# A change to a kernel

A Trainium2 kernel in raw Bass. Each change is traced through the code before it is run; then its result is given, and at the end why.

## The inputs

From the reference program:

~~~python
D_MODEL = 1024
BATCH = 1
SEQ = 256
DEPTH = 1
GRID_W = 64
CTX_LEN = 256
HEAD_DIM = 64
N_Q_HEADS = 8
N_KV_HEADS = 2
Q_PER_KV = N_Q_HEADS // N_KV_HEADS
ATTN_WIDTH = N_Q_HEADS * HEAD_DIM
KV_WIDTH = N_KV_HEADS * HEAD_DIM
WINDOW = 128
BLOCK = 128
ROPE_BASE = 10000.0
ROPE_PAIRS = HEAD_DIM // 4
CONV_WIDTH = D_MODEL // 2
CONV_K = 3
PEER_HEADS = 8
PEER_KEY_DIM = 256
PEER_N_KEYS = 128
PEER_N_EXPERTS = PEER_N_KEYS * PEER_N_KEYS
PEER_TOPK = 16
PEER_CHUNK = 128
N_MOD = 6
EPS = 1e-6
NEG_INF = -1e30
PROJ_SIZES = (ATTN_WIDTH, KV_WIDTH, KV_WIDTH, CONV_WIDTH, CONV_WIDTH, CONV_WIDTH, D_MODEL, D_MODEL)
PROJ_WIDTH = sum(PROJ_SIZES)
PROJ_SPLITS = tuple(int(s) for s in np.cumsum(PROJ_SIZES)[:-1])
KV_START = ATTN_WIDTH
KV_END = ATTN_WIDTH + 2 * KV_WIDTH
DEPTH_2 = 2
N_HEADS = 16
N_KV_HEADS_2 = 4
ROT_DIM = HEAD_DIM // 4
ROPE_THETA = 500000.0
MOBA_BLOCK = 256
MOBA_TOPK = 3
MOBA_QCHUNK = 32
D_FF = 2816
CONV_W = 3
N_A = DEPTH_2 // 2
N_B = DEPTH_2 - N_A
def setup_inputs(seed=0):
    out = dict(first_inputs(seed))
    for name, value in second_inputs(seed + 1).items():
        if name != "x":
            out[name + "_2"] = value
    return out
def setup_inputs(seed=0):
    import zlib
    import numpy as np
    out = dict(_drawn_inputs(seed))
    spreads = {}
    factors = {'attn_sink': 8.0,
     'attn_norm_2': 8.0,
     'kv_norm_2': 8.0,
     'sinks_b_2': 61.225,
     'ffn_norm_2': 4.712,
     'conv_b_2': 8.0,
     'final_norm_2': 8.316}
    for name, (base, spread) in spreads.items():
        noise = np.random.default_rng([zlib.crc32(name.encode()), seed]).standard_normal(out[name].shape)
        drawn = base * np.exp(spread * noise) if base else spread * noise
        out[name] = jnp.asarray(drawn.astype(out[name].dtype))
    for name, factor in factors.items():
        out[name] = (out[name] * factor).astype(out[name].dtype)
    return out
~~~

## The kernel

This version passes the check below. Parts that the changes do not touch are left out, as marked.

~~~python
from contextlib import ExitStack
import numpy as np
import concourse.bass as bass
from concourse import mybir
F32 = mybir.dt.float32
F32R = mybir.dt.float32r
U32 = mybir.dt.uint32
I32 = mybir.dt.int32
ALU = mybir.AluOpType
ACT = mybir.ActivationFunctionType
AX = mybir.AxisListType
P = 128
T = 256
TB = T // P
D = 1024
KT = D // P
# ... lines 17 to 42 left out
CHUNK = 2048
WIDE = 256
ROWS = TB * CHOSEN
PAIR = 2 * D
RING = 8 + TB
DIAGS = 3
PAIRS = 8 * TOPK + 8
GROUPS = TB * PEER_HEADS
LEAD = 2
EARLY_HEADS = LEAD + 1
HALF_AT, OTHER_AT, KEYS_AT = 1, 5, 9
KEPT_HEADS = {5: 5, 6: 6, 7: 7}
RING_JOINS = {TOPK * (h - LEAD): (place, h) for h, place in KEPT_HEADS.items()}
def ring_places():
    free, places, before, last = [0, 1, 2, 8, 9, 3, 4], [], [], {}
    for n in range(ROWS):
        if n in RING_JOINS:
            free.insert(0, RING_JOINS[n][0])
        place = free.pop(0)
        free.append(place)
        places.append(place)
        before.append(last.get(place))
        last[place] = n
    turns = [places[:n].count(place) for n, place in enumerate(places)]
    return places, before, turns
ROW_PLACE, ROW_BEFORE, ROW_TURN = ring_places()
TURN_ROW = CHOSEN + 7
BEFORE_ROWS, SECOND_AT = 9, 8
LAST_ROWS = ROWS - 6
C_IDENT = 0
C_ONES = C_IDENT + P
C_MEAN = C_ONES + P
C_FREQ = C_MEAN + P
C_EPS = C_FREQ + 1
C_IOTA = C_EPS + 1
C_QUADS = C_IOTA + TOPK
C_EARLY = C_QUADS + 14
C_ROT1 = C_EARLY
C_ROT2 = C_ROT1 + P
C_DUP = C_ROT2 + P
C_COS = C_DUP + 2 * P
# ... lines 84 to 90 stand in the diff
V_N2 = V_N1 + KT
V_FINAL1 = V_N2 + KT
V_CONV1 = V_FINAL1 + KT
V_KVN = V_CONV1 + CONV_W * CONV_TILES
V_FINAL2 = V_KVN + KT
V_ATTN = P
V_FFN = V_ATTN + LAYERS * KT
V_CONVB = V_FFN + LAYERS * KT
V_CONVW = 2 * P
V_END = V_CONVW + LAYERS * CONV_W * 2 * FF_TILES
def shape_constants():
    c = np.zeros((P, C_END), np.float32)
    c[:, C_IDENT:C_IDENT + P] = np.eye(P)
    for m in range(P):
        d, base = m % HD, m - m % HD
        quarter, half = HD // 4, HD // 2
        first = (d % half) < quarter
        c[base + (d + quarter if first else d - quarter), C_ROT1 + m] = -1.0 if first else 1.0
        if d < 8:
            c[base + d + 8, C_ROT2 + m] = -1.0
        elif d < 16:
            c[base + d - 8, C_ROT2 + m] = 1.0
        for g in range(2):
            c[g * HD + d, C_DUP + g * P + m] = 1.0
        pair = d % quarter
        freq = np.float32(10000.0) ** (np.float32(-pair) / np.float32(quarter))
        t = np.arange(T)
        where = (t // 64 if d < half else t % 64).astype(np.float32)
        ang = (where * np.float32(freq)).astype(np.float32)
        c[m, C_COS:C_COS + T] = np.cos(ang.astype(np.float64))
        c[m, C_SIN:C_SIN + T] = np.sin(ang.astype(np.float64))
        if d < 16:
            c[m, C_FREQ] = np.float32(500000.0) ** (np.float32(-2 * (d % 8)) / np.float32(16))
    c[:, C_ONES:C_ONES + P] = 1.0
    c[:, C_MEAN:C_MEAN + P] = 1.0 / D
    c[:, C_EPS] = EPS
    q, k = np.arange(P)[:, None], np.arange(P)[None, :]
    low, up, strict = (np.where(v, 0.0, NEG) for v in (k <= q, k >= q, k > q))
    for n, m in ((1, low), (4, up), (8, strict), (9, low)):
        c[:, C_MASK + n * P:C_MASK + (n + 1) * P] = m
    c[:, C_IOTA:C_IOTA + TOPK] = np.arange(TOPK)
# ... lines 132 to 137 left out
        self.before = 0
# ... lines 139 to 152 left out
def build(nc, a, out):
    ctx = ExitStack()
    with ctx:
# ... lines 156 to 159 left out
        const = sb("const", [P, C_END])
# ... lines 161 to 169 left out
        sb("align", [P, ALIGN])
        gain1 = sb("gain1", [P, 3, KT])
# ... lines 172 to 182 left out
        _, c_high, c_low = over(("before_c", [P, 40 * T], F32), ("c_high", [P, KT, T], F32R),
                                ("c_low", [P, KT, T], F32R))
        _, f_high, f_low = over(("before_f", [P, 44 * T], F32), ("f_high", [P, KT, T], F32R),
                                ("f_low", [P, KT, T], F32R))
        arena = sb("arena", [P, 64 * T])
        xT = sb("xT", [P, KT, T])
        hT = sb("hT", [P, KT, T])
        cT = sb("cT", [P, KT, T])
        a_high, a_low = over(("a_high", [P, KT, T], F32R), ("a_low", [P, KT, T], F32R))
# ... lines 192 to 223 left out
        banks = ctx.enter_context(nc.psum_tensor("banks", [P, 8, 512], F32))
        def region(tiles, at):
            return arena[:, at:at + tiles * T].rearrange("p (k t) -> p k t", k=tiles)
# ... lines 227 to 247 left out
        dot_tiles = [region(4, 56 * T), region(4, 60 * T), hT[:, 0:4, :], hT[:, 4:8, :]]
# ... lines 249 to 257 left out
        peer_acc = hT[:, :, :].rearrange("p (b k) t -> p b (k t)", b=TB)
        ident = const[:, C_IDENT:C_IDENT + P]
        ones = const[:, C_ONES:C_ONES + P]
        averaging = const[:, C_MEAN:C_MEAN + P]
        ident_in, const_in = sem("ident_in"), sem("const_in")
# ... lines 263 to 278 left out
        csil_clear, shift_ready = sem("csil_clear"), sem("shift_ready")
        scaled, h_ready = sem("scaled"), sem("h_ready")
# ... lines 281 to 325 left out
        def mask(first, blocks):
            return const[:, C_MASK + first * P:C_MASK + (first + blocks) * P]
# ... lines 328 to 332 left out
        def attention_plan(which):
            heads, each = ((HEADS_1, 2), (HEADS_2, 4), (HEADS_2, 4))[which]
            plan = dict(groups=[], which=which, high=a_high, low=a_low)
# ... lines 336 to 341 left out
            for half, qb, first in order:
# ... lines 343 to 348 left out
                g["bank"] = 6 + qb
# ... lines 350 to 358 left out
            def number_quads(g):
                g["quads"] = []
                for _ in range(len(g["heads"]) * g["blocks"] // 4):
# ... lines 362 to 379 left out
        for g in every_group:
            done = [f["finish"] for f in every_group if f["last"] and f["n"] < g["n"] and f["bank"] == g["bank"]]
# ... lines 382 to 391 left out
        def normed(norm, tiles=KT):
            return norm * KT // 2 + (tiles + 1) // 2
# ... lines 394 to 402 left out
        def add(src, used, kts=KT, split=True):
# ... lines 404 to 406 left out
            c = dict(src=src, used=used, slot=slot, kts=kts, landed=16 * (fills[slot] + 1))
# ... lines 408 to 424 left out
        for l in range(LAYERS):
# ... lines 426 to 431 left out
            proj2_chunks.append([add(src, (proj2_made, done + i + 1)) for i, src in enumerate(srcs)])
# ... lines 433 to 460 left out
        def _(sp):
            held = [None] * SLOTS
            def load(slot, src, used):
                if held[slot] is not None:
                    sp.wait_ge(*held[slot])
                sp.dma_start(wring[:, slot, :], src).then_inc(landed[slot], 16)
# ... lines 467 to 469 left out
            sp.dma_start(xT[:, :, :].rearrange("p k t -> p (k t)"), a["x"]).then_inc(x_in, 16)
            at = 0
            for n, i in enumerate(MOD_ORDER):
                if n == KT // 2:
                    load(chunks[at]["slot"], chunks[at]["src"], chunks[at]["used"])
                    at += 1
                load_mod(i)
            load(chunks[at]["slot"], chunks[at]["src"], chunks[at]["used"])
            at += 1
            sp.dma_start(cT[:, :, :].rearrange("p k t -> p (k t)"), a["ctx"]).then_inc(ctx_in, 16)
            load(chunks[at]["slot"], chunks[at]["src"], chunks[at]["used"])
            at += 1
            sp.dma_start(c_row, a["c_rows"]).then_inc(c_row_in, 16)
            sp.dma_start(const[:, C_EARLY:], a["const"][:, C_EARLY:]).then_inc(const_in, 16)
            for l in range(LAYERS + 1):
                while at < len(chunks):
# ... lines 486 to 497 left out
                    load(c["slot"], c["src"], c["used"])
# ... lines 499 to 526 left out
        def _(pe):
            high_low = ((a_high, a_low), (c_high, c_low), (f_high, f_low))
            def passes(dst, w, x, k, first, last, w_moves=False):
                (wh, wl), (xh, xl) = w, x
                for n, (l, r) in enumerate(((wh, xh), (wh, xl), (wl, xh))):
                    if w_moves:
                        l, r = r, l
                    mm = nc.tensor.matmul(dst, l(k), r(k), start=first and n == 0, stop=last and n == 2)
                return mm
            def tile_pair(bank, c, operand, coming=None, only=(0, 1), columns=0):
                for j in only:
# ... lines 538 to 544 left out
                    for k in range(c["kts"]):
                        if coming is not None and j == only[0] and k % 2 == 0:
                            pe.wait_ge(coming[0], coming[1] + k // 2 + 1)
                        mm = passes(banks[:, bank, j * T:(j + 1) * T],
# ... lines 549 to 552 left out
            def plain_tile(bank, h, rhs, j, coming=False):
# ... lines 554 to 560 left out
                for k in range(KT):
                    if coming:
                        pe.wait_ge(shifted, k + 1)
                    mm = nc.tensor.matmul(banks[:, bank, j * T:(j + 1) * T], w[:, k, j * P:(j + 1) * P],
                                          rhs[:, k, :], start=(k == 0), stop=(k == KT - 1))
                return mm
            def token_major(dst, c, operand, tb, lo, width):
                for k in range(KT):
                    mm = passes(dst, tuple((lambda k, t=t: t[:, c["slot"], :].rearrange("p (k n) -> p k n", k=KT)
# ... lines 570 to 574 left out
            def norm_sum(src=hT):
                nonlocal norms
                for k in range(KT):
                    if k % 2 == 0:
                        pe.wait_ge(norm_squares, (norms * KT + k) // 2 + 1)
                    mm = nc.tensor.matmul(norm_bank(norms), averaging, src[:, k, :], start=(k == 0),
                                          stop=(k == KT - 1))
                mm.then_inc(norm_sums, 1)
                norms += 1
            def norm_sum_added(src=hT):
# ... lines 585 to 589 left out
                for k in range(2):
                    mm = nc.tensor.matmul(norm_bank(norms), averaging, src[:, k, :], start=(k == 0), stop=(k == 1))
                mm.then_inc(norm_sums, 1)
                norms += 1
            def scale_columns(which):
                pe.wait_ge(scale_ready, which + 1)
                for b in range(TB):
                    mm = nc.tensor.matmul(banks[:, 7, b:b + 1], rstd[0:1, 0, b * P:(b + 1) * P], ones[0:1, 0:1],
                                          start=True, stop=True)
                mm.then_inc(rcol_made, 1)
            def mod_chunk(p):
                pe.wait_ge(mod_in[MOD_ORDER[p]], 16)
                if p >= 2:
                    pe.wait_ge(mod_row_read, p - 1)
                for k in range(KT):
                    quad = slice(k % QUADS * QUAD, (k % QUADS + 1) * QUAD)
                    mm = nc.tensor.matmul(banks[quad, 2 + p % 2, 0:WIDE], csil[:, k, :], mod_early[MOD_ORDER[p]][:, k, :],
                                          start=(k < QUADS), stop=(k >= KT - QUADS))
                mm.then_inc(mod_rows, 1)
            def mod_turn(p):
                pe.wait_ge(mod_row_read, p + 1)
                if p > KT // 2:
                    pe.wait_ge(shift_ready, max(1, p - KT // 2 - 1))
                for j in range(2):
                    t = 2 * MOD_ORDER[p] + j
                    mm = nc.tensor.matmul(banks[:, mod_bank(p), 2 * t:2 * t + 2], mod_row[:, p % 2, j * P:(j + 1) * P],
                                          const[:, C_QUADS:C_QUADS + 2], start=True, stop=True)
                mm.then_inc(mod_made, 1)
            def first_projection(g):
                c = in_chunks[1]
                for j in range(2):
                    if g == 0:
                        pe.wait_ge(w_split, 2 * c["split"] + j + 1)
                    if j == 0:
                        pe.wait_ge(h_ready, normed(0, 2 * g + 2))
                    wh, wl = (t[:, c["slot"], :].rearrange("p (k n) -> p k n", k=KT)[:, :, j * P:(j + 1) * P]
                              for t in (whigh, wlow))
                    for k in (2 * g, 2 * g + 1):
                        for n, (w, x) in enumerate(((wh, a_high), (wh, a_low), (wl, a_high))):
                            mm = nc.tensor.matmul(banks[:, 0, j * T:(j + 1) * T], w[:, k, :], x[:, k, :],
                                                  start=(k == 0 and j == 0 and n == 0), stop=(k == KT - 1 and n == 2),
# ... lines 631 to 646 stand in the diff
                if p > KT // 2:
                    first_projection(p - KT // 2 - 1)
            first_projection(3)
            def key_value(j, half):
                c = in_chunks[0]
                wh, wl = (t[:, c["slot"], :].rearrange("p (k n) -> p k n", k=KT)[:, :, half * P:(half + 1) * P]
                          for t in (whigh, wlow))
                pe.wait_ge(w_split, 2 * c["split"] + half + 1)
                for k in range(KT):
                    if k % 2 == 0 and half == 0:
                        pe.wait_ge(h_ready, normed(j, k + 2))
                    mm = passes(banks[:, 3 + 3 * half, j * T:(j + 1) * T], (lambda k: wh[:, k, :], lambda k: wl[:, k, :]),
                                (lambda k: high_low[j][0][:, k, :], lambda k: high_low[j][1][:, k, :]), k, k == 0,
                                k == KT - 1)
                if j == 1:
                    mm.then_inc(kv_made, 1)
            def score(plan, g):
                n = g["n"]
                if n >= 1:
                    pe.wait_ge(score_read, n)
                if plan["which"] > 0:
                    pe.wait_ge(roped2, (None, 5, 10)[plan["which"]] + g["first"] // 4)
                width = g["blocks"] * P
                each = len(g["heads"]) // 2
                for j, h in enumerate(g["heads"]):
                    base = (h % 2) * HD
                    at = (j % each) * width
                    mm = nc.tensor.matmul(banks[:, 2 + j // each, at:at + width],
                                          plan["q"][base:base + HD, h // 2, g["qb"] * P:(g["qb"] + 1) * P],
                                          plan["k"](h)[base:base + HD, 0:width], start=True, stop=True)
                mm.then_inc(score_made, 1)
            def bank_of(quad):
                if quad >= 2:
                    pe.wait_ge(quad_copied, quad - 1)
                return 4 + quad % 2
            def turn_probs(g):
                if g is plans[1]["groups"][0] or g is plans[2]["groups"][0]:
                    pe.wait_ge(roped2, 7 if g is plans[1]["groups"][0] else 11)
                for n, (quad, _e) in enumerate(g["quads"]):
                    bank = bank_of(quad)
                    for b in range(4):
# ... lines 688 to 690 left out
                        mm = nc.tensor.transpose(banks[:, bank, b * P:(b + 1) * P],
                                                 scores[:, g["n"] % 2, at * P:(at + 1) * P], ident)
                    mm.then_inc(quad_turned, 1)
            def weigh(plan, g):
# ... lines 695 to 700 left out
                for n, (quad, e) in enumerate(g["quads"]):
                    pe.wait_ge(quad_copied, quad + 1)
                    for b in range(4):
# ... lines 704 to 706 left out
                        mm = nc.tensor.matmul(banks[:, g["bank"], (h % 8) * HD:(h % 8 + 1) * HD],
# ... lines 708 to 711 left out
            def turn_heads(g):
                pe.wait_ge(o_scaled, g["finish"] + 1)
                bank = bank_of(g["finish_quad"])
                for t in range(4):
                    mm = nc.tensor.transpose(banks[:, bank, t * P:(t + 1) * P], tmp[:, g["qb"], t * P:(t + 1) * P],
# ... lines 717 to 728 left out
            def wo_rows(l, i, only=(0, 1)):
# ... lines 730 to 735 left out
                def product(t, kk, w):
                    at, k = slice(t * P, (t + 1) * P), 2 * i + kk
                    for n, (w, x) in enumerate(((w[0], a_high), (w[0], a_low), (w[1], a_high))):
# ... lines 739 to 755 left out
            for slot in range(plan["slots"]):
# ... lines 757 to 769 left out
                if slot == 6:
                    pe.wait_ge(kv_read, 2)
                    nc.tensor.matmul(banks[:, 3, 0:T], const[:, C_ROT1:C_ROT1 + P], kraw[:, 0:T], start=True,
                                     stop=True).then_inc(rot_made, 1)
                    pe.wait_ge(proj_read, 2)
                    for g in range(2):
                        nc.tensor.matmul(banks[:, 5 + g, :], const[:, C_ROT1:C_ROT1 + P],
                                         q1[:, 2 * g:2 * g + 2, :].rearrange("p k t -> p (k t)"), start=True,
                                         stop=True).then_inc(rot_made, 1)
                if slot == 8:
                    pe.wait_ge(roped, 1)
                    for g in range(2):
                        nc.tensor.matmul(banks[:, 3 + g, :], const[:, C_DUP + g * P:C_DUP + (g + 1) * P], kraw,
# ... lines 783 to 810 left out
            norm_sum(x_squares)
# ... lines 812 to 823 left out
            def turn_h2(g):
                if g >= 2:
                    pe.wait_ge(h2_read, g - 1)
                for j in range(4):
                    kt = 4 * (g % 2) + j
                    mm = nc.tensor.transpose(banks[:, 6 + g % 2, j * P:(j + 1) * P],
                                             hT[:, kt, (g // 2) * P:(g // 2 + 1) * P], ident)
                mm.then_inc(h2_turned, 1)
            def query_half(h, j):
                if h >= 2 and j == 0:
                    pe.wait_ge(pq_read, h - 1)
                mm = plain_tile(h % 2, h, hT, j, coming=h == 0 and j == 0)
# ... lines 836 to 894 left out
            for l in range(LAYERS):
                pending = []
                def rotate():
# ... lines 898 to 906 left out
                    nc.tensor.matmul(banks[:, rot_bank(r), :], const[:, C_ROT2:C_ROT2 + P], raw[:, r % 2, :],
# ... lines 908 to 939 left out
                for slot in range(plan["slots"]):
# ... lines 941 to 949 left out
                    if l == 1 and slot == 5:
                        pe.wait_ge(roped2, 9)
                        for kv in range(KV_HEADS_2):
                            nc.tensor.matmul(banks[:, 6 + kv // 2, (kv % 2) * T:(kv % 2 + 1) * T],
                                             const[:, C_DUP + (kv % 2) * P:C_DUP + (kv % 2 + 1) * P], k2[:, kv // 2, :],
# ... lines 955 to 1015 left out
                def x_by_rows():
                    for b in range(TB):
                        for k in range(KT):
                            nc.tensor.matmul(banks[:, 2 * b + k // 4, (k % 4) * P:(k % 4 + 1) * P],
                                             xT[:, k, b * P:(b + 1) * P], ident, start=(k % 4 == 0), stop=False,
# ... lines 1021 to 1057 left out
        def _(act):
            act.dma_start(vcol[:, 0:P], a["vectors"][:, 0:P]).then_inc(vec_in, 16)
            act.dma_start(const[:, 0:C_EARLY], a["const"][:, 0:C_EARLY]).then_inc(ident_in, 16)
# ... lines 1061 to 1063 left out
            def copy(dst, src):
                return nc.scalar.activation(dst, src, ACT.Copy)
# ... lines 1066 to 1075 left out
                c = next(split_next, None)
                if c is not None:
                    round_weights(c["slot"], c["kts"], c["landed"])
            norms = 0
            def square(src, ready, count, step=1, dst=hT):
                nonlocal norms
                if norms >= 1:
                    act.wait_ge(norm_sums, norms)
                for g in range(4):
                    act.wait_ge(ready, count + (g + 1) * step)
                    nc.scalar.activation(dst[:, 2 * g:2 * g + 2, :], src[:, 2 * g:2 * g + 2, :],
                                         ACT.Square).then_inc(norm_squares, 1)
                norms += 1
            def sqrt(norm):
                act.wait_ge(norm_sums, norm + 1)
                nc.scalar.activation(root[:, norm % 2, :], norm_bank(norm), ACT.Sqrt,
                                     bias=const[:, C_EPS:C_EPS + 1]).then_inc(norm_root, 1)
            def square_x(norm):
                square(xT, x_part, 0, dst=x_squares)
                sqrt(norm)
            def round_gained(part, gain, high, groups=range(4)):
                for g in groups:
                    act.wait_ge(x_part, part + g + 1)
                    for k in (2 * g, 2 * g + 1):
                        ins = nc.scalar.activation(high[:, k, :], xT[:, k, :], ACT.Copy, scale=gain[:, k:k + 1])
                    ins.then_inc(h_rounded, 1)
            def columns_out(which):
                act.wait_ge(rcol_made, which + 1)
                copy(rcol, banks[:, 7, 0:TB]).then_inc(rcol_read, 1)
            def rows_out(i):
                act.wait_ge(mod_rows, i + 1)
                if i >= 2:
                    act.wait_ge(mod_made, i - 1)
                copy(mod_row[:, i % 2, :], banks[:, 2 + i % 2, 0:WIDE]).then_inc(mod_row_read, 1)
            def round_shifted(k2, group, which, src, high):
                for k in (2 * k2, 2 * k2 + 1):
                    ins = nc.scalar.activation(high[:, k, :], src[:, k, :], ACT.Identity,
                                               bias=mod[:, group * KT + k, which:which + 1])
                ins.then_inc(h_rounded, 1)
            act.wait_ge(vec_in, 16)
            act.wait_ge(csil_clear, 1)
# ... lines 1117 to 1136 stand in the diff
            sqrt(1)
            for g in range(4):
                act.wait_ge(scaled, KT + 2 * g + 2)
                round_shifted(g, 0, 1, cT, c_high)
            act.wait_ge(c_row_in, 16)
            nc.scalar.activation(c_row, c_row, ACT.Silu).then_inc(c_row_ready, 1)
            def shift(dst, count, group, which):
                for k in range(KT):
                    act.wait_ge(scaled, count + k + 1)
                    nc.scalar.activation(dst[:, k, :], dst[:, k, :], ACT.Identity,
                                         bias=mod[:, group * KT + k, which:which + 1]).then_inc(shifted, 1)
            dests = [(q1, 0), (q1, 1)]
            for d in (gb, gc, gu):
                dests += [(d, 0), (d, 1)]
            for d in (sg_a, sg_c):
                dests += [(d, part) for part in range(4)]
            def exps(g):
                width = g["blocks"] * P
                act.wait_ge(max_ready, g["n"] + 1)
                for j, h in enumerate(g["heads"]):
                    part = scores[:, g["n"] % 2, j * width:(j + 1) * width]
                    nc.scalar.activation(part, part, ACT.Exp, bias=lowered[:, g["half"], g["qb"], h % 8:h % 8 + 1],
                                         accum_out=expsum[:, g["half"], g["qb"], h % 8:h % 8 + 1]
                                         ).then_inc(exp_ready, 1)
                if g["last"] and g["sink0"] is not None:
                    act.wait_ge(sink_shifted, sinks_before(g) + 1)
                    nc.scalar.activation(sinkexp[:, g["half"], g["qb"], :], sinkexp[:, g["half"], g["qb"], :],
                                         ACT.Exp).then_inc(sink_ready, 1)
            def probs_out(g):
                for quad, e in g["quads"]:
                    act.wait_ge(quad_turned, quad + 1)
                    if e >= 4:
                        act.wait_ge(pv_made, e - 3)
                    copy(probsT[:, e % 4, :], banks[:, 4 + quad % 2, :]).then_inc(quad_copied, 1)
            def heads_out(plan, g):
                act.wait_ge(quad_turned, g["finish_quad"] + 1)
                part = (slice(None), slice(4 * g["half"], 4 * g["half"] + 4), slice(g["qb"] * P, (g["qb"] + 1) * P))
                copy(plan["o"][part], banks[:, 4 + g["finish_quad"] % 2, :].rearrange("p (t q) -> p t q", t=4)
                     ).then_inc(quad_copied, 1)
                act.wait_ge(quad_copied, g["finish_quad"] + 1)
                copy(plan["high"][part], plan["o"][part]).then_inc(o_rounded, 1)
# ... lines 1178 to 1186 left out
            for slot in range(plan["slots"]):
# ... lines 1188 to 1199 left out
                if j == 1 and i < 16:
                    dst, part = dests[i]
                    act.wait_ge(proj_made, i + 1)
                    copy(flat(dst[:, 2 * part:2 * part + 2, :]), banks[:, i % 2, :]).then_inc(proj_read, 1)
# ... lines 1204 to 1221 left out
            for d in (sg_a, sg_c):
                for part in range(4):
                    tiles = flat(d[:, 2 * part:2 * part + 2, :])
                    nc.scalar.activation(tiles, tiles, ACT.Sigmoid).then_inc(gates_ready, 1)
            round_next()
            for g in range(4):
                if g < 2:
                    round_next()
                if g >= 2:
                    for j in (2 * g - 4, 2 * g - 3):
                        act.wait_ge(merge_made, j + 1)
                        pair = slice(2 * j, 2 * j + 2)
                        copy(a_high[:, pair, :], merged[:, pair, :]).then_inc(merge_rounded, 1)
# ... lines 1235 to 1237 left out
            shift(hT, 2 * KT, 3, 0)
# ... lines 1239 to 1262 left out
            def spread(n):
# ... lines 1264 to 1270 left out
                nc.scalar.activation(c, dot, ACT.Copy, scale=share[:, b, k:k + 1]).then_inc(coef_ready, 1)
# ... lines 1272 to 1274 left out
                nc.scalar.activation(diag[:, n % DIAGS, :], ident, ACT.Copy, scale=c).then_inc(diag_ready, 1)
# ... lines 1276 to 1297 left out
            for l in range(LAYERS):
                if l == 0:
# ... lines 1300 to 1302 left out
                    round_gained(4, gain2, a_high)
                    round_weights(query["slot"], KT, query["landed"], only=(1,))
                    round_next()
                    square(xT, x_part, 4)
                    norms += 1
                    for g in range(4):
                        for k in (2 * g, 2 * g + 1):
                            ins = nc.scalar.activation(cT[:, k, :], xT[:, k, :], ACT.Square,
                                                       scale=vcol[:, V_FINAL1 + k:V_FINAL1 + k + 1])
                        ins.then_inc(norm_squares, 1)
                    sqrt(3)
                    round_next()
                    act.wait_ge(ratio_ready, 1)
                    nc.scalar.activation(root[:, 0, :], root[:, 0, :], ACT.Sqrt,
                                         bias=const[:, C_EPS:C_EPS + 1]).then_inc(norm_root, 1)
                else:
# ... lines 1319 to 1323 left out
                    square(xT, x_part, 12)
                    round_gained(12, vcol[:, V_ATTN + KT:V_ATTN + 2 * KT], a_high)
                    sqrt(6)
                    round_next()
                def projected(n):
# ... lines 1329 to 1334 left out
                    if kind == "v":
                        for b in range(TB):
                            ins = nc.scalar.activation(v2[:, b, c * WIDE:(c + 1) * WIDE],
                                                       banks[:, m % 2, b * WIDE:(b + 1) * WIDE], ACT.Copy,
                                                       scale=rcol[:, b:b + 1])
# ... lines 1340 to 1357 left out
                for _ in range(2):
# ... lines 1359 to 1365 left out
                square(xT, x_part, 8 + 8 * l)
                sqrt(5 + 2 * l)
# ... lines 1368 to 1370 left out
                def begin(i, s, first):
# ... lines 1372 to 1377 left out
                    for j in range(2):
                        t = i * 2 + (s * FF_TILES + j)
                        ins = nc.scalar.activation(cbuf[:, s, j, :], ubuf[:, s, j, :], ACT.Identity, bias=vcol[:, bass.ds(t + bias0, 1)],
                                                   scale=vcol[:, bass.ds(t + tap0, 1)])
# ... lines 1382 to 1403 left out
            nc.scalar.activation(rcol[:, 0:1], const[:, C_EPS:C_EPS + 1], ACT.Sqrt)
            for b in range(TB):
# ... lines 1406 to 1412 left out
                nc.scalar.activation(coef[:, 2 * b:2 * b + 1], coef[:, 2 * b:2 * b + 1], ACT.Identity,
                                     bias=const[:, C_EPS:C_EPS + 1], scale=1.0 / D).then_inc(row_mean, 1)
                act.wait_ge(row_mean, b + 1)
                nc.scalar.activation(rcol[:, b:b + 1], coef[:, 2 * b + 1:2 * b + 2], ACT.Sqrt,
                                     bias=coef[:, 2 * b:2 * b + 1], scale=1.0 / D).then_inc(row_root, 1)
                act.wait_ge(row_inverse, b + 1)
                act.wait_ge(rows_gained, 2 * b + 2)
                nc.scalar.activation(tok_a[:, b, 512:D], tok_a[:, b, 512:D], ACT.Copy,
                                     scale=rcol[:, b:b + 1]).then_inc(out_half, 1)
        @block.gpsimd
        def _(pool):
# ... lines 1424 to 1445 left out
            sums = hT[:, 0:2, :].rearrange("p k t -> p (k t)")
            for n, norm in enumerate((6,)):
                for g in range(1, 4):
                    pool.wait_ge(norm_squares, 4 * norm + g + 1)
                    ins = nc.gpsimd.tensor_tensor(sums, sums, hT[:, 2 * g:2 * g + 2, :].rearrange("p k t -> p (k t)"), ALU.add)
                    if g < 3:
                        ins.then_inc(pool_step, 1)
                        pool.wait_ge(pool_step, 2 * n + g)
                ins.then_inc(squares_pooled, 1)
            pool.wait_ge(wo_made, 4 * LAYERS)
            pool.dma_start(final_rows, a["final_rows"]).then_inc(final_rows_in, 16)
        @block.vector
        def _(dve):
            step = Steps(dve, dve_step)
            def flat(v):
                return v.rearrange("p k t -> p (k t)")
            V = nc.vector
            def angles():
                ang, turns = tmp[:, 0, 0:T], tmp[:, 1, 0:T]
                dve.wait_ge(const_in, 16)
                dve.wait_ge(more_in, 48)
                step.link(V.tensor_scalar(sinks, sinks, -1.0, None, ALU.mult))
                step.link(V.tensor_copy(turns, posi))
                step.link(V.tensor_scalar(ang, turns, const[:, C_FREQ:C_FREQ + 1], None, ALU.mult))
                step.link(V.tensor_scalar(turns, ang, float(1 / (2 * np.pi)), None, ALU.mult))
                step.link(V.tensor_scalar(turns, turns, 12582912.0, None, ALU.add))
                step.link(V.tensor_scalar(turns, turns, -12582912.0, None, ALU.add))
                for part in (6.28125, 1.9340515136718750e-3, 1.2556659146e-6):
                    step.link(V.scalar_tensor_tensor(out=ang, in0=turns, scalar=-part, in1=ang, op0=ALU.mult, op1=ALU.add))
                step.link(V.tensor_scalar(ang, ang, 3.1415925, -3.1415925, ALU.min, ALU.max))
                step.link(V.tensor_scalar(turns, ang, -1.0, None, ALU.mult))
                step.link(V.tensor_tensor(turns, turns, ang, ALU.max))
                V.tensor_scalar(tmp[:, 0, T:2 * T], turns, -1.0, float(np.pi / 2), ALU.mult, ALU.add).then_inc(angles_ready, 1)
            split_next = iter(to_split)
            def low_weights(slot, kts, count, only=(0, 1)):
                for j, (w, high, low) in enumerate(zip(*(half_views(slot, kts, t) for t in (wring, whigh, wlow)))):
                    if j not in only:
                        continue
                    dve.wait_ge(w_rounded, count + (j + 1))
                    V.tensor_tensor(low, w, high.bitcast(F32), ALU.subtract).then_inc(w_split, 1)
            def low_next():
                c = next(split_next, None)
                if c is not None:
                    low_weights(c["slot"], c["kts"], 2 * c["split"])
            def low_pair(dst, src, high):
                return V.tensor_tensor(dst, src, high.bitcast(F32), ALU.subtract)
# ... lines 1492 to 1499 stand in the diff
                dve.wait_ge(h_rounded, normed(norm, 2 * g + 2))
                for k in (2 * g, 2 * g + 1):
                    ins = V.scalar_tensor_tensor(out=low[:, k, :], in0=src[:, k, :], scalar=mod[:, k, which:which + 1],
                                                 in1=high[:, k, :].bitcast(F32), op0=ALU.add, op1=ALU.subtract)
                ins.then_inc(h_ready, 1)
            def add_squares(norm, squares):
                for half in range(2):
                    at = 4 * half
                    dve.wait_ge(norm_squares, 4 * norm + 2 * half + 2)
                    step.mark(V.tensor_tensor(flat(squares[:, at:at + 2, :]), flat(squares[:, at:at + 2, :]),
                                              flat(squares[:, at + 2:at + 4, :]), ALU.add))
                step.settle()
                V.tensor_tensor(flat(squares[:, 0:2, :]), flat(squares[:, 0:2, :]), flat(squares[:, 4:6, :]), ALU.add
                                ).then_inc(squares_added, 1)
            def low_group(norm, gain, high, low, g):
                dve.wait_ge(h_rounded, normed(norm, 2 * g + 2))
                for k in (2 * g, 2 * g + 1):
                    ins = V.scalar_tensor_tensor(out=low[:, k, :], in0=xT[:, k, :], scalar=gain[:, k:k + 1],
                                                 in1=high[:, k, :].bitcast(F32), op0=ALU.mult, op1=ALU.subtract)
                ins.then_inc(h_ready, 1)
            def low_gained(norm, gain, high, low):
                for g in range(4):
                    low_group(norm, gain, high, low, g)
            def modulation(first, last, p):
                bias = vcol[:, V_BMOD + first:V_BMOD + last].unsqueeze(2).to_broadcast([P, last - first, 2])
                return V.tensor_tensor(mod[:, first:last, :],
                                       banks[:, mod_bank(p), 2 * first:2 * last].rearrange("p (t s) -> p t s", s=2),
                                       bias, ALU.add)
            def gains(n, group, which, norm):
# ... lines 1529 to 1548 stand in the diff
            low_next()
            norm_inverse(1)
            dve.wait_ge(ctx_in, 16)
            scale(cT, cT, 1, gain1[:, 1, :], scaled)
            for g in range(4):
                low_shifted(1, g, 1, cT, c_high, c_low)
            for _ in range(2):
                low_next()
            cosb = const[:, C_COS:C_COS + T].unsqueeze(1).to_broadcast([P, 2, T])
            sinb = const[:, C_SIN:C_SIN + T].unsqueeze(1).to_broadcast([P, 2, T])
            dot_next = iter(range(len(DOT_TILES)))
            def dot_tile():
                n = next(dot_next)
                w = dot_tiles[n % 4]
                dve.wait_ge(tile_in[n % 4], 16 * (n // 4 + 1))
                V.tensor_tensor_reduce(out=w, in0=w, in1=c_row, scale=1.0, scalar=0.0, op0=ALU.mult, op1=ALU.add,
                                       accum_out=mod[:, DOT_TILES[n], 0:1]).then_inc(tile_used, 1)
            def tap(j, k):
                c = V_CONV1 + j * CONV_TILES + k
                return vcol[:, c:c + 1]
            def rope_key():
                dve.wait_ge(kv_read, 1)
                dve.wait_ge(rot_made, 1)
                step.mark(V.tensor_tensor(tmp[:, 0, 0:T], banks[:, 3, 0:T], const[:, C_SIN:C_SIN + T], ALU.mult))
                step.link(V.tensor_tensor(kraw[:, 0:T], kraw[:, 0:T], const[:, C_COS:C_COS + T], ALU.mult))
                V.tensor_tensor(kraw[:, 0:T], kraw[:, 0:T], tmp[:, 0, 0:T], ALU.add).then_inc(roped, 1)
            def rope_query(g):
                dve.wait_ge(rot_made, g + 2)
                pair = q1[:, 2 * g:2 * g + 2, :]
                if g == 0:
                    dve.wait_ge(roped, 1)
                t = tmp[:, (g + 1) % 2, :].rearrange("p (k t) -> p k t", k=2)
                step.mark(V.tensor_tensor(t, banks[:, 5 + g, :].rearrange("p (k t) -> p k t", k=2), sinb, ALU.mult))
                step.link(V.tensor_tensor(pair, pair, cosb, ALU.mult))
                V.tensor_tensor(pair, pair, t, ALU.add).then_inc(roped, 1)
            def conv_middle():
                dve.wait_ge(proj_read, 8)
                step.link(V.tensor_tensor(flat(gu[:, :, :]), flat(gu[:, :, :]), flat(gc[:, :, :]), ALU.mult))
                for k in range(CONV_TILES):
                    step.mark(V.tensor_scalar(zconv[:, k, :], gu[:, k, :], tap(1, k), None, ALU.mult))
            def conv_left():
# ... lines 1590 to 1604 left out
            def maxima(g):
# ... lines 1606 to 1612 left out
                for j in range(heads):
                    at = (j % each) * width
                    ins = V.tensor_tensor_reduce(
                        out=scores[:, n % 2, j * width:(j + 1) * width],
                        in0=banks[:, 2 + j // each, at:at + width], in1=g["mask"], scale=SCALE,
# ... lines 1618 to 1632 left out
            def normalise(g):
# ... lines 1634 to 1643 left out
                V.tensor_tensor(tmp[:, qb, :].rearrange("p (h d) -> p h d", h=8),
                                banks[:, g["bank"], :].rearrange("p (h d) -> p h d", h=8),
# ... lines 1646 to 1660 left out
            for slot in range(5, plan["slots"]):
# ... lines 1662 to 1675 left out
                if j == 1 and i < 16:
                    low_next()
# ... lines 1678 to 1692 left out
            low_next()
# ... lines 1694 to 1698 left out
            for g in range(8):
# ... lines 1700 to 1702 left out
                if g < 4:
                    V.tensor_tensor(flat(merged[:, sl, :]), banks[:, g, :], flat(sg_a[:, sl, :]),
                                    ALU.mult).then_inc(mix_read, 1)
                    if g % 2:
                        low_next()
                else:
# ... lines 1709 to 1713 left out
                    if g > 4:
                        for j in (g - 5, g - 4)[:1 + (g == 7)]:
                            pair = slice(2 * j, 2 * j + 2)
                            dve.wait_ge(merge_rounded, j + 1)
                            low_pair(flat(a_low[:, pair, :]), flat(merged[:, pair, :]),
                                     flat(a_high[:, pair, :])).then_inc(merge_ready, 1)
                    if g in (6, 7):
                        low_next()
            for g in range(4):
# ... lines 1723 to 1725 left out
                for j in range(2):
                    k = 2 * g + j
                    ins = V.scalar_tensor_tensor(out=xT[:, k, :], in0=banks[:, g, j * T:(j + 1) * T],
                                                 scalar=mod[:, 2 * KT + k, 0:1], in1=xT[:, k, :], op0=ALU.mult,
                                                 op1=ALU.add)
                ins.then_inc(x_part, 1)
                if g == 0:
                    low_next()
# ... lines 1734 to 1738 left out
            scale(hT, xT, 2, gain1[:, 2, :], scaled)
            three = [P, 8, TOPK]
            four = [P, 2, TOPK, TOPK]
            iota = const[:, C_IOTA:C_IOTA + TOPK]
# ... lines 1743 to 1835 left out
            def dot_product(n):
                b, k = divmod(n, CHOSEN)
                dve.wait_ge(row_in[ROW_PLACE[n]], 16 * (ROW_TURN[n] + 1))
                V.tensor_tensor_reduce(out=ring[ROW_PLACE[n]][:, 0:D], in0=ring[ROW_PLACE[n]][:, 0:D], in1=h2tok[:, b, :],
                                       scale=1.0, scalar=0.0, op0=ALU.mult, op1=ALU.add,
                                       accum_out=dots[:, b, k:k + 1]).then_inc(dot_ready, 1)
            def turned_in(b):
                for g in range(2):
                    dve.wait_ge(acc_turned, 2 * b + g + 1)
                    for j in range(4):
                        k = 4 * g + j
                        part = xT[:, k, b * P:(b + 1) * P]
# ... lines 1848 to 1884 left out
            low_gained(2, gain2, a_high, a_low)
            low_weights(query["slot"], KT, 2 * query["split"], only=(1,))
            low_next()
# ... lines 1888 to 1890 left out
            def both_norms():
# ... lines 1892 to 1895 left out
                low_next()
# ... lines 1897 to 1899 left out
            def x_out():
                dve.wait_ge(norm_squares, 20)
                for k in range(KT):
                    ins = V.scalar_tensor_tensor(out=xT[:, k, :], in0=xT[:, k, :],
# ... lines 1904 to 1909 left out
            for l in range(LAYERS):
                if l == 0:
                    add_squares(3, hT)
# ... lines 1913 to 1915 left out
                else:
                    low_gained(5, vcol[:, V_ATTN + KT:V_ATTN + 2 * KT], a_high, a_low)
                    low_next()
# ... lines 1919 to 1921 left out
                def rope_chunk(n):
# ... lines 1923 to 1926 left out
                    dst = (q2 if kind == "q" else k2)[:, 2 * c:2 * c + 2, :]
                    src = raw[:, r % 2, :].rearrange("p (k t) -> p k t", k=2)
                    t = tmp[:, r % 2, :].rearrange("p (k t) -> p k t", k=2)
                    dve.wait_ge(proj2_read, m + n + 1)
                    step.mark(V.tensor_tensor(dst, src, cosb2, ALU.mult))
# ... lines 1932 to 1934 left out
                    V.tensor_tensor(dst, dst, t, ALU.add).then_inc(roped2, 1)
                    r += 1
                plan, chunks2 = plans[1 + l], len(proj2[l])
                for slot in range(plan["slots"]):
# ... lines 1939 to 1944 left out
                    if j == 1 and n < chunks2:
                        low_next()
# ... lines 1947 to 1949 left out
                for _ in range(2):
                    low_next()
                dve.wait_ge(x_scaled, 1)
                to_ffn = (3, 6)[l], vcol[:, V_FFN + l * KT:V_FFN + (l + 1) * KT], f_high, f_low
                for g in range(4):
                    dve.wait_ge(wo_made, 4 * l + g + 1)
                    ins = V.tensor_tensor(flat(xT[:, 2 * g:2 * g + 2, :]), banks[:, g, :],
                                          flat(xT[:, 2 * g:2 * g + 2, :]), ALU.add)
# ... lines 1958 to 1963 left out
                low_next()
                add_squares(5 + 2 * l, hT)
# ... lines 1966 to 1968 left out
                STEP = 4
# ... lines 1970 to 1974 left out
                def taps(i, s, count):
                    begun, done = ((gate_begun, gate_done), (value_begun, value_done))[s]
                    dve.wait_ge(begun, i + (f0 + 1))
                    for back in (1, 2):
# ... lines 1979 to 1986 left out
                        if back == 1:
                            dve.wait_ge(dve_step, count + (2 * s + 2))
                    ins.then_inc(done, 1)
                def ffn(i, last=False):
                    count = i * STEP + step.n
# ... lines 1992 to 1994 left out
                    taps(i, 0, count)
# ... lines 1996 to 1998 left out
                    taps(i, 1, count)
# ... lines 2000 to 2016 left out
                low_next()
                if l == LAYERS - 1:
                    break
                for g in range(4):
                    dve.wait_ge(*((fall_made, g + 1) if g < 3 else (down_made, FF_STEPS)))
                    ins = V.tensor_tensor(flat(xT[:, 2 * g:2 * g + 2, :]), banks[:, g, :],
                                          flat(xT[:, 2 * g:2 * g + 2, :]), ALU.add)
# ... lines 2024 to 2029 left out
                low_next()
# ... lines 2031 to 2068 left out
def kernel(**inputs):
# ... lines 2070 to 2076 left out
    arrays["const"] = shape_constants()
# ... lines 2078 to 2095 left out
~~~

## The check

Each version is built for the chip and then run in the instruction-level simulator with its race detector on. The run must end, and the outputs must be finite and agree with the reference within bounds. A version can fail by a data race, a semaphore race, a deadlock, NaN or inf, wrong values, a read of memory that it has not written, or a refusal by the build. The simulator fills memory that was never written with NaN and refuses most reads of bytes that still belong to an earlier tile.

## Change 1, to the kernel above

~~~diff
--- before.py
+++ after.py
@@ -84,7 +84,7 @@
 C_SIN = C_COS + T
 C_MASK = C_SIN + T
 C_END = C_MASK + 10 * P
-ALIGN = 8
+ALIGN = 24
 V_C = 0
 V_BMOD = 16
 V_N1 = V_BMOD + MOD_TILES
@@ -631,16 +631,18 @@
                                                   skip_group_check=True)
                 if g == 3:
                     mm.then_inc(proj_made, 1)
+            def constant_products(count, bank):
+                for _ in range(count):
+                    nc.tensor.matmul(banks[:, bank, 0:T], averaging, const[:, 0:T], start=True, stop=True)
+            pe.wait_ge(ident_in, 16)
+            norm_sum()
             pe.wait_ge(cond_ready, 1)
             for p in range(KT // 2):
                 mod_chunk(p)
-                if p == 0:
-                    pe.wait_ge(ident_in, 16)
-                else:
+                if p > 0:
                     mod_turn(p - 1)
-                if p == 1:
-                    norm_sum()
             mod_turn(KT // 2 - 1)
+            constant_products(4, 4)
             for p in range(KT // 2, KT):
                 mod_chunk(p)
                 mod_turn(p)
@@ -1117,20 +1119,16 @@
             nc.scalar.activation(csil[:, :, 0:2].rearrange("p k s -> p s k"),
                                  vcol[:, V_C:V_C + 16].rearrange("p (s k) -> p s k", s=2), ACT.Silu).then_inc(cond_ready, 1)
             square(xT, x_in, 16, step=0)
+            act.wait_ge(ident_in, 16)
+            sqrt(0)
             for p in range(KT // 2):
                 rows_out(p)
-                if p == 2:
-                    act.wait_ge(ident_in, 16)
-                    sqrt(0)
             round_next()
-            act.wait_ge(scaled, KT)
             for p in range(KT // 2, KT):
                 rows_out(p)
-                if p > KT // 2:
-                    act.wait_ge(shift_ready, p - KT // 2)
-                    round_shifted(p - KT // 2 - 1, 0, 0, hT, a_high)
-            act.wait_ge(shift_ready, KT // 2)
-            round_shifted(3, 0, 0, hT, a_high)
+                act.wait_ge(scaled, 2 * (p - KT // 2) + 2)
+                act.wait_ge(shift_ready, p - KT // 2 + 1)
+                round_shifted(p - KT // 2, 0, 0, hT, a_high)
             round_next()
             square(cT, ctx_in, 16, step=0, dst=ctx_squares)
             round_next()
@@ -1492,8 +1490,8 @@
             def norm_inverse(i):
                 dve.wait_ge(norm_root, i + 1)
                 step.link(V.reciprocal(rstd[:, i % 2, :], root[:, i % 2, :]))
-            def scale(dst, src, i, gain, ready):
-                for k in range(KT):
+            def scale(dst, src, i, gain, ready, tiles=range(KT)):
+                for k in tiles:
                     V.scalar_tensor_tensor(out=dst[:, k, :], in0=src[:, k, :], scalar=gain[:, k:k + 1],
                                            in1=rstd[:, i % 2, :], op0=ALU.mult, op1=ALU.mult).then_inc(ready, 1)
             def low_shifted(norm, g, which, src, high, low):
@@ -1529,20 +1527,20 @@
                 return V.scalar_tensor_tensor(out=gain1[:, n, :], in0=mod[:, group * KT:(group + 1) * KT, which],
                                               scalar=1.0, in1=vcol[:, norm:norm + KT], op0=ALU.add, op1=ALU.mult)
             norm_inverse(0)
-            low_next()
             dve.wait_ge(mod_made, KT // 2)
             dve.wait_ge(vec_in, 16)
             dve.wait_ge(x_in, 16)
             step.link(modulation(KT, 2 * KT, 0))
             step.link(gains(0, 1, 0, V_N1))
             step.link(gains(1, 1, 1, V_N1))
-            scale(hT, xT, 0, gain1[:, 0, :], scaled)
+            scale(hT, xT, 0, gain1[:, 0, :], scaled, range(4))
+            low_next()
             for g in range(4):
                 dve.wait_ge(mod_made, KT // 2 + g + 1)
                 modulation(2 * g, 2 * g + 2, KT // 2 + g).then_inc(shift_ready, 1)
-                if g > 0:
-                    low_shifted(0, g - 1, 0, hT, a_high, a_low)
-            low_shifted(0, 3, 0, hT, a_high, a_low)
+                if g == 0:
+                    scale(hT, xT, 0, gain1[:, 0, :], scaled, range(4, KT))
+                low_shifted(0, g, 0, hT, a_high, a_low)
             dve.sem_inc(mod_ready, 1)
             low_next()
             add_squares(1, ctx_squares)
~~~

### Trace

1. The hunks, in order.
   - `ALIGN` goes from 8 to 24. `sb("align", [P, ALIGN])` grows by 16 fp32 words, 64 bytes per partition.
   - PE prologue: new `constant_products` writes `banks[:, 4, 0:T]`. The `ident_in` wait and `norm_sum()` move ahead of `cond_ready`. `constant_products(4, 4)` runs after `mod_turn(3)`.
   - ACT prologue: `ident_in` and `sqrt(0)` move ahead of `rows_out(0)`. Each `round_shifted(p - 4)` now runs in trip p, behind `scaled` and `shift_ready` waits.
   - DVE `scale`: gains a `tiles` argument, default `range(KT)`.
   - DVE prologue: `scale` of norm 0 is split into tiles 0-3 and 4-7. The first `low_next()` moves between `scale` and the loop. `low_shifted(0, g)` runs in trip g.

2. ALIGN. The tensor has no handle, so nothing reads it; it shifts later addresses by 64 bytes. That is a multiple of every element size used and of 32 bytes, so the start-alignment rule for operands holds. The allocations that would give the total are left out and the growth is small, so no sum is formed.

3. Does the early `norm_sum()` read bytes that are not yet there? `averaging` is columns 256 to 383 of `const`, inside `const[:, 0:C_EARLY]`, which the ACT queue loads with `.then_inc(ident_in, 16)`. PE waits for 16 first. The squares come from `square(xT, x_in, 16, step=0)`, which increments `norm_squares` per pair. With norms = 0 the PE waits are 1, 2, 3, 4 at k = 0, 2, 4, 6, before each pair. Closed. `mod_turn` reads `C_QUADS`, also below `C_EARLY`, and its `ident_in` wait is now earlier still.

4. Can PE and ACT now wait in a circle? ACT order: Silu with `cond_ready`, `square`, `ident_in`, `sqrt(0)` waiting `norm_sums` 1, then `rows_out(0)`. PE order: `ident_in`, `norm_sum` waiting on squares, then `cond_ready`. ACT needs nothing from `mod_chunk` before `sqrt(0)`, and PE's sum needs only the squares. `csil_clear` is waited before the Silu as before. No cycle. `bias=const[:, C_EPS:C_EPS + 1]` is in the early part too.

5. Does `sqrt(0)` reading `norm_bank(0)` collide with `mod_chunk(0)` and `mod_chunk(1)` writing banks 2 and 3? `norm_bank` is left out, but the old order bounds it. There the sum was made after `mod_chunk(1)`, `mod_chunk(2)` then wrote bank 2, and `sqrt(0)` followed `rows_out(2)`. A sum in bank 2 would have been overwritten. Bank 3 was written by `mod_chunk(3)`, which needs only `mod_row_read` 2, so it could run beside the old `sqrt(0)`. The old `mod_turn(1)` was equally free to run between the sum and its read, so the bank of the first turns is not the norm bank either. The collision closes.

6. Bank 4 under `constant_products`. The right operand, `const[:, 0:256]`, is identity and ones, landed with `ident_in`; all are fp32 in SBUF, output 256 fp32 columns in one bank, `start=True`. The products follow `mod_turn(3)`, whose `pe.wait_ge(mod_row_read, 4)` is met by ACT's `rows_out(3)`, after `sqrt(0)` on ACT's strict FIFO. A norm bank equal to 4 would thus be read already. Printed prologue products use bank 0 (`first_projection`), 2 and 3 (`mod_chunk`). The remaining question is `mod_bank(0..3)`: were it 4, the products would overwrite columns 16 to 31 while DVE reads them after `mod_made` 4. The definition of `mod_bank` is left out, so this stays open without evidence of a fault. Later users of bank 4, such as the score quads, overwrite and wait on their own chains.

7. ACT trip p = 4. `rows_out(4)` waits `mod_rows` 5 and `mod_made` 3. Then `scaled` 2 and `shift_ready` 1. DVE reaches `mod_made` 4 because `mod_turn(3)` needs only `rows_out(3)`. It scales tiles 0-3 (`scaled` = 4), then `low_next()` waits `w_rounded`, supplied by ACT's `round_next()` before trip 4. Next DVE waits `mod_made` 5: PE's `mod_turn(4)` needs `mod_row_read` 5, which ACT gave before its new waits. `modulation(0, 2, 4)` makes `shift_ready` 1, and ACT rounds tiles 0, 1, `h_rounded` = 1.

8. DVE then scales tiles 4-7 (`scaled` = 8) and runs `low_shifted(0, 0)`, waiting `normed(0, 2)` = (2 + 1)//2 = 1. Met; `h_ready` = 1.

9. Trip p = 5. PE `mod_turn(5)` needs `mod_row_read` 6 and `shift_ready` 1. ACT's `rows_out(5)` needs `mod_rows` 6 and `mod_made` 4. Both arrive. `mod_made` 6 releases DVE g = 1, giving `shift_ready` 2; ACT has `scaled` 4 and rounds tiles 2, 3. PE's `first_projection(0)` waits `h_ready` 1 and the weight split; one `low_next()` still precedes the loop, as it did.

10. Trip p = 7. PE `mod_turn(7)` waits `shift_ready` max(1, 2) = 2, already met. ACT waits `scaled` 8 and `shift_ready` 4; DVE g = 3 waits `mod_made` 8, made by `mod_turn(7)` after `rows_out(7)`. `first_projection(2)` needs `h_ready` 3 and the final `first_projection(3)` needs 4. `low_shifted(0, 3)` gives 4. No trip waits on a later one.

11. Is data ordered for the earlier readers? `low_shifted(0, g)` reads `mod` and `hT` that DVE just wrote; the Trainium skill warns that DVE's DRAIN does not make same-engine read-after-write safe. Here `h_rounded` g + 1 comes from ACT after it waited `shift_ready` g + 1 and `scaled` 2g + 2, which are completions of exactly those writes. Closed through the wait chain. `gain1` and `rstd` are read after `step.link`.

12. Write-after-read on `hT`: DVE overwrites the squares only after `norm_root` 1, which follows `norm_sums` 1, after PE's last read. The totals of `scaled` (8), `h_rounded` (4), `h_ready` (4), `shift_ready` (4) and `norm_squares` are unchanged, so `act.wait_ge(scaled, KT + 2 * g + 2)` still counts the context norm. `scale` does not advance `step.n`, so FFN step counts hold.

13. `a_high` tiles 0, 1 are now written before `rows_out(5)` rather than after. If that memory carried chunk weights, the old version would already have overwritten it before chunks 6 and 7 were guaranteed consumed; the only difference is chunk 5's weights. The overlay under `a_high` is left out, and no printed line puts such weights there.

14. Weighing: the semaphore walk closes with no cycle and the same totals. The riskiest new access is the write of bank 4; the old norm-bank reader is closed by `pe.wait_ge(mod_row_read, p + 1)`, while `mod_bank` is not visible. Smaller remainders are the 64 bytes and the overlay. The forecast is a pass.

Verdict before the run: it passes the check (chance of passing: 83 in 100).

### Result

The version passed the check. It also gave the right result on a Trainium2 chip.

## Why change 1 passed

A near version read memory that it had not written, or went out of bounds:

~~~text
RuntimeError: Attempt to read data for sbuf tensor const (id: 6) accessed memory that's uninitialized
~~~

From that version to this one:

~~~diff
--- before.py
+++ after.py
@@ -634,5 +634,5 @@
             def constant_products(count, bank):
                 for _ in range(count):
-                    nc.tensor.matmul(banks[:, bank, 0:T], averaging, const[:, C_COS:C_COS + T], start=True, stop=True)
+                    nc.tensor.matmul(banks[:, bank, 0:T], averaging, const[:, 0:T], start=True, stop=True)
             pe.wait_ge(ident_in, 16)
             norm_sum()
~~~

The place most easily broken is the operand of the new `constant_products`, a product whose result no printed line reads. It still reads `averaging` and `const[:, 0:T]` from SBUF, and `const` arrives in two loads. The ACT queue loads `const[:, 0:C_EARLY]` and increments `ident_in`. The SP queue loads `const[:, C_EARLY:]` later, after the `ctx` and `c_row` loads, and increments `const_in`.

Of these two loads, PE has waited only for the first, by `pe.wait_ge(ident_in, 16)`, on the printed path. Columns 0 to 255 are identity and ones, and `averaging` is 256 to 383. All lie below `C_EARLY`, which is 14 past `C_QUADS`, so the one wait covers both operands.

The near version read `const[:, C_COS:C_COS + T]` instead. `C_COS` is `C_EARLY` plus 512, so those bytes belong to the second load, and no printed PE wait names `const_in`. The message names `const` and uninitialized memory, which fits this operand, the only line that differs.

The deciding rule comes from the Trainium skill's DMA page and the message: data has landed once that DMA's own semaphore is full, the semaphore of an earlier load does not show it, and discarding a result does not excuse an unwritten input. The moved norm, scale and shift work is still ordered, by waits of which some have new places and counts: `scaled`, `shift_ready`, `h_rounded` and `mod_made` close without a cycle.

The trace in hindsight. The forecast was right. Step 6 decided it: it placed `const[:, 0:256]` in the load that `ident_in` covers. Step 3 did the same for `averaging`, and steps 7 to 10 closed the handshake among PE, ACT and DVE. On recount, no semaphore count is false. Step 13 is too narrow: its "only difference" holds for tiles 0 and 1 alone, since tiles 2, 3 and tiles 4, 5 of `a_high` are likewise now written before `rows_out(6)` and `rows_out(7)` rather than after, which concerns the weights of chunks 6 and 7. Step 6 left `mod_bank` open and step 13 left the overlay under `a_high` open; both rest on left-out lines, and the passing run settles them only for this version in the simulator, with a right result on the chip beside it. Step 2 formed no space total, and the build settles that. The trace did not name the second load of `const` as the nearby danger.

To carry over. When a discarded or filler matmul is added early in a kernel whose constant tensor is loaded in parts, check which load brings each operand's columns and that the engine has waited on that load's semaphore.
